# A change to a kernel

A Trainium2 kernel in raw Bass. Each change is traced through the code before it is run; then its result is given, and at the end why.

## The inputs

From the reference program:

~~~python
D_MODEL = 1024
BATCH = 1
SEQ = 2048
DEPTH = 1
DEC_BATCH = 8
DEC_SEQ = 16
PAST_LEN = 1024
CHUNK = 64
D_MIX = D_MODEL
D_A = D_MIX // 2
A_GROUPS = 4
A_GROUP_DIM = D_A // A_GROUPS
GMLP_CHUNK = 128
D_B = D_MIX - D_A
B_HEADS = 8
B_HEAD_DIM = D_B // B_HEADS
CONV_WIDTH = 4
LRU_C = 8.0
N_GROUPS = 4
EXPERTS_PER_GROUP = 8
N_EXPERTS = N_GROUPS * EXPERTS_PER_GROUP
TOP_K_INNER = 2
D_EXPERT = D_MODEL // 2
MOE_BLOCK = 128
EPS = 1e-6
kernel_name = "hymba_gmlp_rglru_hier_moe_stream_step"
~~~

The reference program's inputs, by name, type and shape:

~~~text
x_prompt: float32 [1, 2048, 1024]
x_sample: float32 [8, 16, 1024]
state_conv: float32 [1, 8, 3, 512]
state_rglru: float32 [1, 8, 512]
norm1_g: float32 [1, 1024]
w_in: float32 [1, 1024, 2048]
gmlp_ln_g: float32 [1, 512]
gmlp_ln_b: float32 [1, 512]
gmlp_w_s: float32 [1, 4, 128, 128]
gmlp_b_s: float32 [1, 4, 128]
conv_w: float32 [1, 4, 512]
conv_b: float32 [1, 512]
lru_w_a: float32 [1, 8, 64, 64]
lru_b_a: float32 [1, 8, 64]
lru_w_x: float32 [1, 8, 64, 64]
lru_b_x: float32 [1, 8, 64]
lru_lambda: float32 [1, 512]
w_out: float32 [1, 1024, 1024]
norm2_g: float32 [1, 1024]
router_group_w: float32 [1, 1024, 4]
router_group_b: float32 [1, 4]
router_expert_w: float32 [1, 1024, 32]
router_expert_b: float32 [1, 32]
expert_w_gate: float32 [1, 32, 1024, 512]
expert_w_up: float32 [1, 32, 1024, 512]
expert_w_down: float32 [1, 32, 512, 1024]
final_norm_g: float32 [1024]
~~~

## The kernel

This version passes the check below. Parts that the changes do not touch are left out, as marked.

~~~python
from contextlib import ExitStack
import concourse.bass as bass
from concourse import mybir
ALU = mybir.AluOpType
ACT = mybir.ActivationFunctionType
AX = mybir.AxisListType
F32 = mybir.dt.float32
U32 = mybir.dt.uint32
I32 = mybir.dt.int32
P = 128
D = 1024
KD = D // P
DA = 512
NC = DA // P
GT = 2
G = GT * P
SEQ = 2048
NPG = SEQ // G
STREAMS, FRAMES = 8, 16
NTOK = SEQ + STREAMS * FRAMES
NTILE = NTOK // P
TAPS = 4
NG, EPG = 4, 8
NE = NG * EPG
DE = 512
KE = DE // P
SIZES = (180, 156, 140, 132, 128)
CH = SIZES[0]
HF = CH // 2
CPE = -(-NTOK // CH)
SLOTS = CPE * CH
TMIN = 66
NW = NE + 1
NROW = NTOK + CH
EPS = 1e-6
GELU_C = 0.7978845608028654
BANKS = 8
BANK = 512
N_PAD = 96
FB = 8
class PsumJobs:
    def __init__(self, segments):
        self.first, self.per, self.where = {}, {}, {}
        done = [0] * BANKS
        for name, times, jobs in segments:
            per = [0] * BANKS
            for j, job in enumerate(jobs):
                self.where[name, job] = (j % BANKS, per[j % BANKS])
                per[j % BANKS] += 1
            self.first[name], self.per[name] = list(done), per
            done = [d + times * p for d, p in zip(done, per)]
    def bank(self, seg, job):
        return self.where[seg, job][0]
    def before(self, seg, it, job):
        b, u = self.where[seg, job]
        return it * self.per[seg][b] + (self.first[seg][b] + u)
# ... lines 57 to 66 left out
PAIRS = range(KD // 2)
JOBS = PsumJobs([
# ... lines 69 to 79 left out
def squares(g, what, t):
    if what == "in":
        if isinstance(g, int) and g == 0:
            return t
        return (g - 1) * 2 * GT + GT + t
    if isinstance(g, int) and g >= NPG - 1:
        return (NPG - 1) * 2 * GT + GT + 1 + (g - NPG + 1) * GT + t
    return g * 2 * GT + 2 * GT + t
def hymba_step(nc, a):
    with ExitStack() as ctx:
        def sb(name, shape, dt=F32):
            return ctx.enter_context(nc.sbuf_tensor(name, shape, dt))
        def sem(name):
            return ctx.enter_context(nc.semaphore(name))
        acc = nc.dram_tensor("acc_rows", [NROW, D], F32).ap()
        h2_rows = nc.dram_tensor("h2_rows", [NROW, D], F32).ap()
        table = nc.dram_tensor("slot_table", [NE * SLOTS + CH, 2], U32).ap()
        w_in = sb("w_in_sb", [P, KD * 2048])
        w_out = sb("w_out_sb", [P, KD * D])
        w_in_v = w_in[:].rearrange("p (k n) -> p k n", k=KD)
        w_out_v = w_out[:].rearrange("p (k n) -> p k n", k=KD)
        xa = sb("xa", [P, GT, D])
        xr = sb("xr", [P, GT, D])
# ... lines 103 to 107 left out
        ri = sb("ri", [P, 2, NC, G])
        aT = sb("aT", [P, NC, G])
        qT = sb("qT", [P, NC, G])
# ... lines 111 to 115 left out
        g1b = sb("g1b", [P, D])
# ... lines 117 to 126 left out
        before = sb("before", [P, P])
# ... lines 128 to 135 left out
        h0s = sb("h0s", [P, NC, STREAMS])
        mhalf = sb("mhalf", [P, NC])
        pad = sb("pad", [P, N_PAD])
        ssq = sb("ssq", [P, FB])
        rstd = sb("rstd", [P, FB])
        vst = sb("vst", [P, GT, NC, 6])
        vmv = sb("vmv", [P, GT, NC, 2])
        vrs = sb("vrs", [P, GT, NC])
# ... lines 144 to 162 left out
        whole = sb("whole", [P, NW])
# ... lines 164 to 169 left out
        over = by_size[:, 4]
# ... lines 171 to 173 left out
        plan = sb("plan", [1, 2 * P + len(SIZES)], I32)
        idx_in = sb("idx_in", [HF, 2, 2], U32)
        idx_out = sb("idx_out", [HF, 2, 2], U32)
        o = 0
        wg_e = w_in[:, o:o + KD * DE].rearrange("p (k f) -> p k f", k=KD)
        o += KD * DE
        wu_e = w_in[:, o:o + KD * DE].rearrange("p (k f) -> p k f", k=KD)
# ... lines 181 to 185 left out
        ysb = w_in[0:HF, o:o + 2 * D].rearrange("p (h d) -> p h d", h=2)
# ... lines 187 to 192 left out
        o += KE * CH
        yT = w_out[:, o:o + KD * CH].rearrange("p (k n) -> p k n", k=KD)
        tinit = aT[:].rearrange("p a b -> p (a b)")[:, 0:2 * CH].bitcast(U32).rearrange("p (n t) -> p n t", t=2)
        zrow = qT[:].rearrange("p a b -> p (a b)")
        fb = [w_in[:, b * D:(b + 1) * D] for b in range(FB)]
        fsq = [w_in[:, (FB + b) * D:(FB + b + 1) * D] for b in range(FB)]
        ps = [ctx.enter_context(nc.psum_tensor(f"ps{b}", [P, BANK], F32)) for b in range(BANKS)]
        psum_full = [sem(f"psum_full{b}") for b in range(BANKS)]
        psum_read = [sem(f"psum_read{b}") for b in range(BANKS)]
# ... lines 202 to 207 left out
        const_dve = sem("const_dve")
# ... lines 209 to 211 left out
        table_ready = sem("table_ready")
# ... lines 213 to 217 left out
        xn_ready = sem("xn_ready")
# ... lines 219 to 247 left out
        plan_ready = sem("plan_ready")
        w_loaded = [sem(f"w_loaded{i}") for i in range(4)]
        ix_loaded = sem("ix_loaded")
        io_loaded = sem("io_loaded")
        xg_loaded = sem("xg_loaded")
        sg_ready = sem("sg_ready")
        y_added = sem("y_added")
        moe_done = sem("moe_done")
        moe_carry = sem("moe_carry")
        fg_loaded = sem("fg_loaded")
        f_loaded = [sem(f"f_loaded{b}") for b in range(FB)]
        f_sq = sem("f_sq")
        f_link = sem("f_link")
        f_rs = sem("f_rs")
        f_ready = sem("f_ready")
        f_stored = [sem(f"f_stored{b}") for b in range(FB)]
        def wait(eng, s, value):
            if not (isinstance(value, int) and value <= 0):
                eng.wait_ge(s, value)
        def wait_full(eng, seg, it, job):
            eng.wait_ge(psum_full[JOBS.bank(seg, job)], JOBS.before(seg, it, job) + 1)
            return ps[JOBS.bank(seg, job)]
# ... lines 270 to 272 left out
        def wait_out(eng, seg, it, job):
            eng.wait_ge(psum_read[JOBS.bank(seg, job)], JOBS.before(seg, it, job) + 1)
        def full(seg, job):
            return psum_full[JOBS.bank(seg, job)]
        def read(seg, job):
            return psum_read[JOBS.bank(seg, job)]
        pads = iter(range(N_PAD))
        def carry(eng):
            n = next(pads)
            return eng.tensor_tensor(pad[:, n:n + 1], mhalf[:, 0:1], mhalf[:, 0:1], ALU.mult)
        N_CONST = 12
        def size_ends(eng):
            return [0] + [eng.value_load(plan[0:1, 2 * P + k:2 * P + k + 1], min_val=k + 1, max_val=P - 1)
                          for k in range(len(SIZES))]
        def pair(bank, size):
            return bank[:, 0:2 * CH].rearrange("p (k n) -> p k n", n=CH)[:, :, 0:size]
        block = ctx.enter_context(nc.Block())
        @block.sync
        def _(sp):
# ... lines 292 to 305 left out
            def load_w(lo):
                sp.dma_start(w_in_v[:, :, lo:lo + DA], win[:, :, lo:lo + DA]).then_inc(w1_loaded[lo // DA], 16)
# ... lines 308 to 339 left out
            for q in range(4):
                sp.dma_start(tv[q], tinit[0:NE * CPE // 4].rearrange("p n t -> p (n t)")).then_inc(table_ready, 16)
            sp.dma_start(table[NE * SLOTS:].rearrange("(a n) c -> a (n c)", a=1),
                         tinit[0:1].rearrange("p n t -> p (n t)")).then_inc(table_ready, 16)
            sp.wait_ge(const_dve, 3)
            for dst in (acc, h2_rows):
                for h in range(2):
                    r = NTOK + HF * h
                    sp.dma_start(dst[r:r + HF], zrow[0:HF]).then_inc(table_ready, 16)
            sp.dma_start(w_out_v, a["w_out"].rearrange("(k p) n -> p k n", p=P)).then_inc(const_w2, 16)
            def rows(dst, g, t):
                n = g * GT + t
                return dst[0:NTOK].rearrange("(n p) d -> n p d", p=P)[bass.ds(n, 1)].rearrange("a p d -> p (a d)")
            def group(seg, it, g, nxt, tiles):
                for t in range(nxt):
                    if t == 0:
                        wait_full(sp, seg, it, "xT3")
                    load_x(g + 2, t, xa, xa_loaded)
                for t in range(tiles):
                    wait_out(sp, seg, it, f"o{t}1")
                    sp.dma_start(rows(acc, g, t), xr[:, t]).then_inc(acc_stored[t], 16)
                for t in range(tiles):
                    sp.wait_ge(h2_ready[t], g + 1)
                    sp.dma_start(rows(h2_rows, g, t), (xa if seg == "last" else xr)[:, t]).then_inc(h2_stored[t], 16)
# ... lines 364 to 389 left out
            def weights(e, piece):
                wgd = a["w_gate"].rearrange("e (k p) f -> e p k f", p=P)
                wud = a["w_up"].rearrange("e (k p) f -> e p k f", p=P)
                wdd = a["w_down"].rearrange("e (f p) d -> e p f d", p=P)
                def at(x, lo, hi):
                    return x[bass.ds(e, 1)].rearrange("a p k f -> p (a k) f")[:, :, lo:hi]
                if piece < 2:
                    lo, hi = DE // 2 * piece, DE // 2 * (piece + 1)
                    sp.dma_start(wg_e[:, :, lo:hi], at(wgd, lo, hi)).then_inc(w_loaded[piece], 16)
                    sp.dma_start(wu_e[:, :, lo:hi], at(wud, lo, hi)).then_inc(w_loaded[piece], 16)
                else:
                    lo, hi = ((0, D - 2 * P), (D - 2 * P, D))[piece - 2]
                    sp.dma_start(wd_e[:, :, lo:hi], at(wdd, lo, hi)).then_inc(w_loaded[piece], 16)
            for piece in range(4):
                weights(0, piece)
            group("last", 0, NPG, 0, 1)
            wait_out(sp, "plan", 0, "plan")
            chunks = sp.value_load(plan[0:1, 2 * P + len(SIZES) - 1:2 * P + len(SIZES)], min_val=len(SIZES), max_val=P - 1)
            with sp.Fori(1, chunks) as q:
                e = sp.value_load(plan[0:1, bass.ds(q, 1)], min_val=0, max_val=NE - 1)
                for piece, job in enumerate(("gu1", "gu3", "y2", "y3")):
                    wait_full(sp, "chunk", q - 1, job)
                    weights(e, piece)
            sp.wait_ge(xn_ready, GT * NPG + 1)
            sp.dma_start(g1b[:], a["final_g"].broadcast_to([P, D])).then_inc(fg_loaded, 16)
            sp.wait_ge(moe_done, 1)
            def load_f(it, b):
                wait(sp, f_stored[b], 16 * it)
                sp.dma_start(fb[b], acc[0:NTOK].rearrange("(n p) d -> n p d", p=P)[bass.ds(it * FB + b, 1)]
                             .rearrange("a p d -> p (a d)")).then_inc(f_loaded[b], 16)
            for b in range(FB):
                load_f(0, b)
            with sp.Fori(1, NTILE // FB) as it:
                for b in range(FB):
                    load_f(it, b)
            load_f(NTILE // FB, 0)
            sp.wait_ge(state_out, 16 * (NC + 4))
            for t in range(GT):
                n = NPG + (t == 0)
                sp.wait_ge(acc_stored[t], 16 * n)
                sp.wait_ge(h2_stored[t], 16 * n)
            for b in range(FB):
                sp.wait_ge(f_stored[b], 16 * (NTILE // FB + (b == 0)))
        @block.gpsimd
        def _(pool):
            def made(ins, s=const_pool):
                ins.then_inc(s, 1)
            pool.nop().then_inc(pay_free, 1)
            nc.gpsimd.memset(ident[:], 0.0).then_inc(pool_link, 1)
            nc.gpsimd.memset(before[:], 1.0).then_inc(pool_link, 1)
            nc.gpsimd.memset(mhalf[:], -0.5).then_inc(pool_link, 1)
            pool.wait_ge(pool_link, 3)
# ... lines 442 to 478 left out
            def group(g, tiles, prev, ahead):
                for t in range(tiles):
                    pool.wait_ge(var_ready, g * GT + t + 1)
                    carry(pool)
                    nc.gpsimd.tensor_scalar(vrs[:, t], vmv[:, t, :, 1], EPS, None, ALU.add).then_inc(vrs_link, 1)
                    pool.wait_ge(vrs_link, g * GT + t + 1)
                    nc.gpsimd.tensor_tensor(vrs[:, t], vrs[:, t], mhalf[:], ALU.pow).then_inc(vrs_ready, 1)
                for t in range(ahead):
                    root(t, squares(g + 1, "in", t))
                for t in range(prev):
                    scatter((g - 1) * GT + t, t)
                for t in range(tiles):
                    root(GT + t, squares(g, "x1", t))
                if prev:
                    pool.wait_ge(scattered, 16 * 2 * GT * g)
                    pool.nop().then_inc(pay_free, 1)
            group(0, GT, 0, GT)
            pool.wait_ge(table_ready, 16 * 9)
            with pool.Fori(1, NPG - 1) as g:
                group(g, GT, GT, GT)
            group(NPG - 1, GT, GT, 1)
            group(NPG, 1, GT, 0)
            scatter(GT * NPG, 0)
            pool.wait_ge(scattered, 16 * 2 * NTILE)
            def load_index_at(row, dst, s):
                pool.dma_start(dst[:], table[bass.ds(row, CH)].rearrange("(p h) c -> p h c", h=2)).then_inc(s, 16)
            def gather():
                for h in range(2):
                    pool.indirect_dma_start(xg[:, h, :], None, h2_rows,
                                            bass.IndirectOffsetOnAxis(ap=idx_in[:, h, 0:1], axis=0)).then_inc(xg_loaded, 16)
            load_index_at(0, idx_in, ix_loaded)
            for t in range(GT):
                pool.wait_ge(h2_stored[t], 16 * (NPG + (t == 0)))
                pool.wait_ge(acc_stored[t], 16 * (NPG + (t == 0)))
            wait_full(pool, "last", 0, "o01")
# ... lines 514 to 516 left out
            chunks = pool.value_load(plan[0:1, 2 * P + len(SIZES) - 1:2 * P + len(SIZES)], min_val=len(SIZES), max_val=P - 1)
            def load_index(q, dst, s):
                row = pool.value_load(plan[0:1, bass.ds(q + P, 1)], min_val=0, max_val=NE * SLOTS)
                load_index_at(row, dst, s)
            pool.wait_ge(xg_loaded, 32)
            load_index(1, idx_in, ix_loaded)
            pool.wait_ge(ix_loaded, 32)
            wait_full(pool, "pre", 0, "xT3")
            gather()
            pool.nop().then_inc(moe_carry, 1)
            with pool.Fori(0, chunks) as q:
                load_index(q, idx_out, io_loaded)
                pool.wait_ge(xg_loaded, 32 * q + 64)
                load_index(q + 2, idx_in, ix_loaded)
                pool.wait_ge(ix_loaded, 16 * q + 48)
                wait_full(pool, "chunk", q, "xT3")
                pool.wait_ge(moe_carry, 2 * q + 1)
                carry(pool).then_inc(moe_carry, 1)
                gather()
                wait_out(pool, "chunk", q, "r10")
                wait_out(pool, "chunk", q, "r11")
                pool.wait_ge(io_loaded, 16 * q + 16)
                pool.wait_ge(moe_carry, 2 * q + 2)
                carry(pool).then_inc(moe_carry, 1)
                for h in range(2):
                    pool.indirect_dma_start(acc, bass.IndirectOffsetOnAxis(ap=idx_out[:, h, 0:1], axis=0),
                                            ysb[:, h, :], None, compute_op=ALU.add).then_inc(y_added, 16)
                pool.wait_ge(y_added, 32 * q + 32)
            pool.wait_ge(xg_loaded, 32 * chunks + 64)
            pool.nop().then_inc(moe_done, 1)
            def final(it, b):
                k = it * FB + b
                pool.wait_ge(f_sq, k + 2)
                carry(pool)
                nc.gpsimd.tensor_scalar(rstd[:, b:b + 1], ssq[:, b:b + 1], 1.0 / D, EPS, ALU.mult,
                                        ALU.add).then_inc(f_link, 1)
                pool.wait_ge(f_link, k + 1)
                nc.gpsimd.tensor_tensor(rstd[:, b:b + 1], rstd[:, b:b + 1], mhalf[:, 0:1], ALU.pow).then_inc(f_rs, 1)
            with pool.Fori(0, NTILE // FB) as it:
                for b in range(FB):
                    final(it, b)
            final(NTILE // FB, 0)
        @block.tensor
        def _(pe):
            def inputs(seg, it, tiles, have):
                n = tiles * P
                pe.wait_ge(xn_ready, have)
                for j in range(4):
                    bank = wait_free(pe, seg, it, f"xT{j}")
                    for kk in range(2):
                        for t in range(tiles):
                            mm = pe.transpose(bank[:, kk * n + t * P:kk * n + (t + 1) * P],
                                              xa[:, t, (2 * j + kk) * P:(2 * j + kk + 1) * P], ident[:])
                    mm.then_inc(full(seg, f"xT{j}"), 1)
# ... lines 571 to 664 left out
            inputs("start", 0, GT, GT)
            wait_out(pe, "start", 0, "xT3")
            group("first", 0, 0, GT, 0, GT)
            pe.wait_ge(const_dve, 4)
            with pe.Fori(1, NPG - 1) as g:
                group("loop", g - 1, g, GT, GT, GT)
            group("final", 0, NPG - 1, GT, GT, 1)
# ... lines 672 to 694 left out
            def chunk(q, size):
                for f in range(KE):
                    bank = wait_free(pe, "chunk", q, f"gu{f}")
                    if f % 2 == 0:
                        pe.wait_ge(w_loaded[f // 2], 32 * q + 32)
                    for m, w in enumerate((wg_e, wu_e)):
                        for k in range(KD):
                            mm = pe.matmul(bank[:, m * CH:m * CH + size], w[:, k, f * P:(f + 1) * P],
                                           xTm[:, k, :, 0:size // 2],
                                           start=(k == 0), stop=(k == KD - 1))
                    mm.then_inc(full("chunk", f"gu{f}"), 1)
                columns("chunk", q, q + 1, size)
                wait_out(pe, "chunk", q, f"gu{KE - 1}")
                for j in PAIRS:
                    bank = wait_free(pe, "chunk", q, f"y{j}")
                    if j == 0 or j == 3:
                        pe.wait_ge(w_loaded[2 + j // 3], 16 * q + 16)
                    for k in range(2):
                        d = (2 * j + k) * P
                        for f in range(KE):
                            mm = pe.matmul(bank[:, k * CH:k * CH + size], wd_e[:, f, d:d + P], hTm[:, f, 0:size],
                                           start=(f == 0), stop=(f == KE - 1))
                    mm.then_inc(full("chunk", f"y{j}"), 1)
                for i in range(2):
                    wait_out(pe, "chunk", q, f"y{1 + 2 * i}")
                    for h in range(2):
                        bank = wait_free(pe, "chunk", q, f"r{i}{h}")
                        for d in range(4):
                            at, n = h * (size // 2), max(size // 2, TMIN)
                            mm = pe.transpose(bank[0:n, d * P:(d + 1) * P], yT[:, 4 * i + d, at:at + n], ident[:])
                        mm.then_inc(full("chunk", f"r{i}{h}"), 1)
                wait_out(pe, "chunk", q, "xT3")
# ... lines 727 to 730 left out
        def _(act):
# ... lines 732 to 740 left out
            def square(src, col, n):
                wait(act, sq_ready, n)
                nc.scalar.activation(h2T[:].rearrange("p a b -> p (a b)"), src, ACT.Square,
                                     accum_out=ssq[:, col:col + 1]).then_inc(sq_ready, 1)
# ... lines 745 to 750 left out
            def group(seg, it, g, tiles, prev, ahead):
                n = tiles * P
                act.wait_ge(halo_ready, g + 1)
                for p in range(2):
                    if 0 < p <= prev:
                        h2_columns(seg, it, p - 1, g - 1, squares(g - 1, "x1", prev - 1) + 1)
                    bank = wait_full(act, seg, it, f"xb{p}")
                    if seg == "last":
                        for cc in range(2):
                            ins = nc.scalar.copy(xbs[:, 2 * p + cc, :, TAPS - 1:],
                                                 bank[:, cc * n:(cc + 1) * n].rearrange("p (s f) -> p s f", f=FRAMES))
                    else:
                        ins = nc.scalar.copy(xbT[:, 2 * p:2 * p + 2, TAPS - 1:],
                                             bank[:, 0:2 * n].rearrange("p (c n) -> p c n", c=2))
                    ins.then_inc(read(seg, f"xb{p}"), 1)
                if prev > 1:
                    h2_columns(seg, it, 1, g - 1, squares(g - 1, "x1", prev - 1) + 1)
                for c in range(NC):
                    bank = wait_full(act, seg, it, f"ga{c}")
                    for m in range(2):
                        ins = nc.scalar.activation(ri[:, m, c, 0:n], bank[:, m * n:(m + 1) * n], ACT.Sigmoid,
                                                   bias=nb[:, m, c:c + 1])
                    ins.then_inc(read(seg, f"ga{c}"), 1)
                for t in range(prev):
                    router_exp(t, g - 1)
                for t in range(ahead):
                    act.wait_ge(xa_loaded[t], 16 * g + 32)
                    square(xa[:, t], t, squares(g + 1, "in", t))
                if seg == "first":
                    act.wait_ge(table_ready, 16 * 9)
                    act.wait_ge(const_dve, 9)
                wait_out(act, seg, it, f"ga{NC - 1}")
                for c in range(NC):
                    nc.scalar.activation(aT[:, c, 0:n], ri[:, 0, c, 0:n], ACT.Exp, scale=nsp[:, c:c + 1])
                    nc.scalar.activation(ri[:, 0, c, 0:n], ri[:, 0, c, 0:n], ACT.Tanh, scale=nsp[:, c:c + 1])\
                        .then_inc(at_ready, 1)
                for p in range(2):
                    bank = wait_full(act, seg, it, f"gg{p}")
                    v = bank[:, 0:2 * n].rearrange("p (c n) -> p c n", c=2)
                    nc.scalar.copy(gS[:, 2 * p:2 * p + 2, 0:n], v)
                    nc.scalar.activation(gt[:, 2 * p:2 * p + 2, 0:n], v, ACT.Square)\
                        .then_inc(read(seg, f"gg{p}"), 1)
                act.wait_ge(gin_ready, g + 1)
                nc.scalar.activation(gt[:, :, 0:n], gt[:, :, 0:n], ACT.Tanh, scale=GELU_C).then_inc(gth_ready, 1)
                act.wait_ge(q_ready, g + 1)
                nc.scalar.activation(qT[:, :, 0:n], qT[:, :, 0:n], ACT.Sqrt, scale=-1.0).then_inc(gain_ready, 1)
                if ahead:
                    input_columns(seg, it, ahead)
                for t in range(tiles):
                    wait_out(act, seg, it, f"o{t}1")
                    square(xr[:, t], GT + t, squares(g, "x1", t))
# ... lines 802 to 805 left out
            act.wait_ge(conv_loaded, 16 * 6)
            nc.scalar.activation(lamt[:, 0], lam[:], ACT.Relu, scale=-1.0).then_inc(act_link, 1)
            nc.scalar.activation(lamt[:, 1], lam[:], ACT.Abs).then_inc(act_link, 1)
            act.wait_ge(act_link, 2)
            nc.scalar.activation(lamt[:, 1], lamt[:, 1], ACT.Exp, scale=-1.0).then_inc(act_link, 1)
            act.wait_ge(act_link, 3)
            act.wait_ge(const_dve, 4)
            nc.scalar.activation(lamt[:, 2], lamt[:, 1], ACT.Ln, bias=ones[:, 0:1]).then_inc(act_link, 1)
            group("first", 0, 0, GT, 0, GT)
            with act.Fori(1, NPG - 1) as g:
# ... lines 816 to 820 left out
            def x_columns(seg, q, size):
                for j in PAIRS:
                    bank = wait_full(act, seg, q, f"xT{j}")
                    both = bank[:, 0:2 * CH].rearrange("p (x n) -> p x n", n=HF)[:, :, 0:size // 2]
                    nc.scalar.copy(xTm[:, 2 * j:2 * j + 2].rearrange("p k h n -> p (k h) n")[:, :, 0:size // 2], both)\
                        .then_inc(read(seg, f"xT{j}"), 1)
            def chunk(q, size):
                for f in range(KE):
                    bank = wait_full(act, "chunk", q, f"gu{f}")
                    nc.scalar.activation(sg[:, f, 0:size], bank[:, 0:size], ACT.Silu).then_inc(sg_ready, 1)
                x_columns("chunk", q, size)
                act.wait_ge(io_loaded, 16 * q + 16)
                for i in range(2):
                    bank = wait_full(act, "chunk", q, f"r{i}0")
                    nc.scalar.activation(ysb[0:size // 2, 0, i * BANK:(i + 1) * BANK], bank[0:size // 2, :], ACT.Copy,
                                         scale=idx_out[0:size // 2, 0, 1:2].bitcast(F32)).then_inc(read("chunk", f"r{i}0"), 1)
            x_columns("pre", 0, CH)
            wait_out(act, "plan", 0, "plan")
            ends = size_ends(act)
            for k, size in enumerate(SIZES):
                with act.Fori(ends[k], ends[k + 1]) as q:
                    chunk(q, size)
            def final(it, b):
                act.wait_ge(f_loaded[b], 16 * it + 16)
                act.wait_ge(f_sq, it * FB + 1)
                nc.scalar.activation(fsq[b], fb[b], ACT.Square,
                                     accum_out=ssq[:, b:b + 1]).then_inc(f_sq, 1)
            def store(it, b):
                act.wait_ge(f_ready, it * FB + b + 1)
                act.dma_start(a["y"].rearrange("(n p) d -> n p d", p=P)[bass.ds(it * FB + b, 1)]
                              .rearrange("a p d -> p (a d)"), fb[b]).then_inc(f_stored[b], 16)
            act.nop().then_inc(f_sq, 1)
            with act.Fori(0, NTILE // FB) as it:
                for b in range(FB):
                    final(it, b)
                    if b >= 2:
                        store(it, b - 2)
                for b in range(FB - 2, FB):
                    store(it, b)
            final(NTILE // FB, 0)
            store(NTILE // FB, 0)
        @block.vector
        def _(dve):
            V = nc.vector
            def linked(s):
                state = [0, 0]
                def start(base):
                    state[0], state[1] = base, 0
                def link(ins):
                    state[1] += 1
                    ins.then_inc(s, 1)
                    dve.wait_ge(s, state[0] + state[1])
# ... lines 873 to 877 left out
            def input_rows(g, tiles):
                for t in range(tiles):
                    dve.wait_ge(rs_ready, squares(g, "in", t) + 1)
                    V.scalar_tensor_tensor(out=xa[:, t], in0=xa[:, t], scalar=rstd[:, t:t + 1], in1=g1b[:],
                                           op0=ALU.mult, op1=ALU.mult).then_inc(xn_ready, 1)
            V.memset(wgate[:], 0.0).then_inc(const_dve, 1)
            V.memset(wsTs[:], 0.0).then_inc(const_dve, 1)
            V.memset(zrow[:], 0.0).then_inc(const_dve, 1)
            V.memset(ones[:], 1.0).then_inc(const_dve, 1)
            V.memset(gl[:], -3.0e38).then_inc(const_dve, 1)
            V.memset(count[:], 0.0).then_inc(const_dve, 1)
            V.memset(hlast[:], 0.0).then_inc(const_dve, 1)
            V.memset(xbT[:, :, 0:TAPS - 1], 0.0).then_inc(halo_ready, 1)
            dve.wait_ge(const_dve, 7)
            dve.wait_ge(g1_loaded, 16)
            input_rows(0, GT)
            dve.wait_ge(conv_loaded, 16 * 6)
            dve.wait_ge(act_link, 4)
            V.tensor_tensor(lamt[:, 0], lamt[:, 0], lamt[:, 2], ALU.add).then_inc(const_dve, 1)
            dve.wait_ge(const_dve, 8)
            V.tensor_scalar(nsp[:], lamt[:, 0], -8.0, None, ALU.mult).then_inc(const_dve, 1)
            MAIN, CHOOSE, ASSIGN = 22, 13, 9
            def group(seg, it, g, tiles, prev, ahead):
# ... lines 901 to 942 left out
                    V.tensor_tensor(vn[:, t], vn[:, t], lnbb[:], ALU.add).then_inc(vn_ready, 1)
                wait_out(dve, seg, it, f"ga{NC - 1}")
                if seg == "first":
                    dve.wait_ge(table_ready, 16 * 9)
                iv, rv, av, qv = ri[:, 1, :, 0:n], ri[:, 0, :, 0:n], aT[:, :, 0:n], qT[:, :, 0:n]
                link(V.tensor_tensor(iv, iv, xcT[:, :, 0:n], ALU.mult))
                dve.wait_ge(at_ready, NC * g + NC)
# ... lines 950 to 1124 left out
            def chunk(q, size):
                for f in range(KE):
                    bank = ps[JOBS.bank("chunk", f"gu{f}")]
                    dve.wait_ge(sg_ready, KE * q + f + 1)
                    V.tensor_tensor(hTm[:, f, 0:size], bank[:, CH:CH + size], sg[:, f, 0:size], ALU.mult)\
                        .then_inc(read("chunk", f"gu{f}"), 1)
                for j in PAIRS:
                    bank = wait_full(dve, "chunk", q, f"y{j}")
                    V.tensor_copy(yT[:, 2 * j:2 * j + 2, 0:size], pair(bank, size)).then_inc(read("chunk", f"y{j}"), 1)
                dve.wait_ge(io_loaded, 16 * q + 16)
                for i in range(2):
                    bank = wait_full(dve, "chunk", q, f"r{i}1")
                    V.tensor_scalar(ysb[0:size // 2, 1, i * BANK:(i + 1) * BANK], bank[0:size // 2, :],
                                    idx_out[0:size // 2, 1, 1:2].bitcast(F32), None, ALU.mult)\
                        .then_inc(read("chunk", f"r{i}1"), 1)
            for k, size in enumerate(SIZES):
                with dve.Fori(ends[k], ends[k + 1]) as q:
                    chunk(q, size)
            dve.wait_ge(fg_loaded, 16)
            def final(it, b):
                dve.wait_ge(f_rs, it * FB + b + 1)
                V.scalar_tensor_tensor(out=fb[b], in0=fb[b], scalar=rstd[:, b:b + 1], in1=g1b[:],
                                       op0=ALU.mult, op1=ALU.mult).then_inc(f_ready, 1)
            with dve.Fori(0, NTILE // FB) as it:
                for b in range(FB):
                    final(it, b)
            final(NTILE // FB, 0)
def kernel(**inputs):
    import numpy as np
    import concourse.bacc as bacc
    from concourse.bass_utils import run_bass_kernel_spmd
    x = {n: np.ascontiguousarray(v) for n, v in inputs.items()}
    cols = lambda v: np.ascontiguousarray(v.reshape(-1, NC, P).transpose(2, 1, 0))
    arrays = {
        "x": np.concatenate([x["x_prompt"].reshape(SEQ, D), x["x_sample"].reshape(-1, D)]),
        "conv_state": cols(x["state_conv"][0].reshape(-1, DA)).reshape(P, NC, STREAMS, TAPS - 1),
        "h0": cols(x["state_rglru"][0]),
        "norm1_g": x["norm1_g"], "w_in": x["w_in"][0], "ln_g": x["gmlp_ln_g"], "ln_b": x["gmlp_ln_b"],
        "w_sT": np.ascontiguousarray(x["gmlp_w_s"][0].transpose(0, 2, 1)),
        "b_s": x["gmlp_b_s"][0].reshape(1, NC * P),
        "conv_w": cols(x["conv_w"][0]), "conv_b": cols(x["conv_b"])[:, :, 0].copy(),
        "lru_w": np.stack([x["lru_w_a"][0], x["lru_w_x"][0]]),
        "gate_b": np.stack([cols(x[n].reshape(1, DA))[:, :, 0] for n in ("lru_b_a", "lru_b_x")], axis=1),
        "lam": cols(x["lru_lambda"])[:, :, 0].copy(),
        "w_out": x["w_out"][0], "norm2_g": x["norm2_g"],
        "router_gw": x["router_group_w"][0], "router_ew": x["router_expert_w"][0],
        "router_b": np.concatenate([x["router_group_b"], x["router_expert_b"]], axis=1),
        "w_gate": x["expert_w_gate"][0], "w_up": x["expert_w_up"][0], "w_down": x["expert_w_down"][0],
        "final_g": x["final_norm_g"].reshape(1, D),
    }
    outs = {"y": (NTOK, D), "conv_p": (P, NC, TAPS - 1), "h_p": (P, NC), "v_s": (STREAMS * FRAMES, DA),
            "conv_s": (P, NC, STREAMS, TAPS - 1), "h_s": (P, NC, STREAMS)}
    nc = bacc.Bacc("TRN2", target_bir_lowering=False, num_devices=1)
    aps = {n: nc.dram_tensor(f"in_{n}", v.shape, F32, kind="ExternalInput").ap() for n, v in arrays.items()}
    aps |= {n: nc.dram_tensor(f"out_{n}", v, F32, kind="ExternalOutput").ap() for n, v in outs.items()}
    hymba_step(nc, aps)
    r = run_bass_kernel_spmd(nc, [{f"in_{n}": v for n, v in arrays.items()}], core_ids=[0]).results[0]
    y = r["out_y"]
    rows = lambda v: np.moveaxis(v, (1, 0), (-2, -1)).reshape(*v.shape[2:], DA)
    return (y[:SEQ].reshape(1, SEQ, D), y[SEQ:].reshape(STREAMS, FRAMES, D),
            rows(r["out_conv_p"]).reshape(1, 1, TAPS - 1, DA), rows(r["out_h_p"]).reshape(1, 1, DA),
            r["out_v_s"].reshape(1, STREAMS, FRAMES, DA), rows(r["out_conv_s"]).reshape(1, STREAMS, TAPS - 1, DA),
            rows(r["out_h_s"]).reshape(1, STREAMS, DA))
~~~

## The check

Each version is built for the chip and then run in the instruction-level simulator with its race detector on. The run must end, and the outputs must be finite and agree with the reference within bounds. A version can fail by a data race, a semaphore race, a deadlock, NaN or inf, wrong values, a read of memory that it has not written, or a refusal by the build. The simulator fills memory that was never written with NaN and refuses most reads of bytes that still belong to an earlier tile. The race detector takes semaphore waits and drains, with what follows from them, as order. Queue order serves between TensorE's matmuls and transposes, except in the row-tile case below; on another engine it does not order a compute instruction's write after an earlier compute instruction's read, whatever the distance. It also counts as data races, when nothing orders them, two engines on one PSUM bank and 32-partition quadrant, reads included; two matmuls from different row tiles of one tiling mode into one bank and quadrant; and two Pool instructions in which different Q7 cores both read or both write the same 16 partitions, the cores being counted from each operand's start partition. A wait on an engine's compute instruction covers its earlier compute instructions. Most reads of SBUF or PSUM bytes last written under another tensor's name are refused, padding included.

## Change 1, to the kernel above

~~~diff
--- before.py
+++ after.py
@@ -31,13 +31,12 @@
 SLOTS = CPE * CH
 TMIN = 66
 NW = NE + 1
-NROW = NTOK + CH
 EPS = 1e-6
 GELU_C = 0.7978845608028654
 BANKS = 8
 BANK = 512
 N_PAD = 96
-FB = 8
+RG = 4
 class PsumJobs:
     def __init__(self, segments):
         self.first, self.per, self.where = {}, {}, {}
@@ -91,8 +90,8 @@
             return ctx.enter_context(nc.sbuf_tensor(name, shape, dt))
         def sem(name):
             return ctx.enter_context(nc.semaphore(name))
-        acc = nc.dram_tensor("acc_rows", [NROW, D], F32).ap()
-        h2_rows = nc.dram_tensor("h2_rows", [NROW, D], F32).ap()
+        acc = nc.dram_tensor("acc_rows", [NTOK, D], F32).ap()
+        h2_rows = nc.dram_tensor("h2_rows", [NTOK, D], F32).ap()
         table = nc.dram_tensor("slot_table", [NE * SLOTS + CH, 2], U32).ap()
         w_in = sb("w_in_sb", [P, KD * 2048])
         w_out = sb("w_out_sb", [P, KD * D])
@@ -136,8 +135,8 @@
         h0s = sb("h0s", [P, NC, STREAMS])
         mhalf = sb("mhalf", [P, NC])
         pad = sb("pad", [P, N_PAD])
-        ssq = sb("ssq", [P, FB])
-        rstd = sb("rstd", [P, FB])
+        ssq = sb("ssq", [P, RG])
+        rstd = sb("rstd", [P, RG])
         vst = sb("vst", [P, GT, NC, 6])
         vmv = sb("vmv", [P, GT, NC, 2])
         vrs = sb("vrs", [P, GT, NC])
@@ -174,6 +173,8 @@
         plan = sb("plan", [1, 2 * P + len(SIZES)], I32)
         idx_in = sb("idx_in", [HF, 2, 2], U32)
         idx_out = sb("idx_out", [HF, 2, 2], U32)
+        idx_nx = sb("idx_nx", [HF, 2, 2], U32)
+        idx_y = sb("idx_y", [HF, 2, 2], U32)
         o = 0
         wg_e = w_in[:, o:o + KD * DE].rearrange("p (k f) -> p k f", k=KD)
         o += KD * DE
@@ -193,9 +194,9 @@
         o += KE * CH
         yT = w_out[:, o:o + KD * CH].rearrange("p (k n) -> p k n", k=KD)
         tinit = aT[:].rearrange("p a b -> p (a b)")[:, 0:2 * CH].bitcast(U32).rearrange("p (n t) -> p n t", t=2)
-        zrow = qT[:].rearrange("p a b -> p (a b)")
-        fb = [w_in[:, b * D:(b + 1) * D] for b in range(FB)]
-        fsq = [w_in[:, (FB + b) * D:(FB + b + 1) * D] for b in range(FB)]
+        part = xa[0:HF]
+        yfin = xr[0:HF]
+        junk = ri[:].rearrange("p a b c -> p (a b c)")[0:HF].rearrange("p (h d) -> p h d", h=2)
         ps = [ctx.enter_context(nc.psum_tensor(f"ps{b}", [P, BANK], F32)) for b in range(BANKS)]
         psum_full = [sem(f"psum_full{b}") for b in range(BANKS)]
         psum_read = [sem(f"psum_read{b}") for b in range(BANKS)]
@@ -248,19 +249,20 @@
         plan_ready = sem("plan_ready")
         w_loaded = [sem(f"w_loaded{i}") for i in range(4)]
         ix_loaded = sem("ix_loaded")
-        io_loaded = sem("io_loaded")
         xg_loaded = sem("xg_loaded")
         sg_ready = sem("sg_ready")
-        y_added = sem("y_added")
-        moe_done = sem("moe_done")
+        nx_loaded = sem("nx_loaded")
+        io_ready = sem("io_ready")
+        part_loaded = sem("part_loaded")
+        part_stored = sem("part_stored")
+        iy_ready = sem("iy_ready")
+        ysq_ready = sem("ysq_ready")
+        yms_ready = sem("yms_ready")
+        yrs_ready = sem("yrs_ready")
+        yfin_ready = sem("yfin_ready")
+        y_stored = sem("y_stored")
         moe_carry = sem("moe_carry")
         fg_loaded = sem("fg_loaded")
-        f_loaded = [sem(f"f_loaded{b}") for b in range(FB)]
-        f_sq = sem("f_sq")
-        f_link = sem("f_link")
-        f_rs = sem("f_rs")
-        f_ready = sem("f_ready")
-        f_stored = [sem(f"f_stored{b}") for b in range(FB)]
         def wait(eng, s, value):
             if not (isinstance(value, int) and value <= 0):
                 eng.wait_ge(s, value)
@@ -341,11 +343,6 @@
                 sp.dma_start(tv[q], tinit[0:NE * CPE // 4].rearrange("p n t -> p (n t)")).then_inc(table_ready, 16)
             sp.dma_start(table[NE * SLOTS:].rearrange("(a n) c -> a (n c)", a=1),
                          tinit[0:1].rearrange("p n t -> p (n t)")).then_inc(table_ready, 16)
-            sp.wait_ge(const_dve, 3)
-            for dst in (acc, h2_rows):
-                for h in range(2):
-                    r = NTOK + HF * h
-                    sp.dma_start(dst[r:r + HF], zrow[0:HF]).then_inc(table_ready, 16)
             sp.dma_start(w_out_v, a["w_out"].rearrange("(k p) n -> p k n", p=P)).then_inc(const_w2, 16)
             def rows(dst, g, t):
                 n = g * GT + t
@@ -412,24 +409,11 @@
                     weights(e, piece)
             sp.wait_ge(xn_ready, GT * NPG + 1)
             sp.dma_start(g1b[:], a["final_g"].broadcast_to([P, D])).then_inc(fg_loaded, 16)
-            sp.wait_ge(moe_done, 1)
-            def load_f(it, b):
-                wait(sp, f_stored[b], 16 * it)
-                sp.dma_start(fb[b], acc[0:NTOK].rearrange("(n p) d -> n p d", p=P)[bass.ds(it * FB + b, 1)]
-                             .rearrange("a p d -> p (a d)")).then_inc(f_loaded[b], 16)
-            for b in range(FB):
-                load_f(0, b)
-            with sp.Fori(1, NTILE // FB) as it:
-                for b in range(FB):
-                    load_f(it, b)
-            load_f(NTILE // FB, 0)
             sp.wait_ge(state_out, 16 * (NC + 4))
             for t in range(GT):
                 n = NPG + (t == 0)
                 sp.wait_ge(acc_stored[t], 16 * n)
                 sp.wait_ge(h2_stored[t], 16 * n)
-            for b in range(FB):
-                sp.wait_ge(f_stored[b], 16 * (NTILE // FB + (b == 0)))
         @block.gpsimd
         def _(pool):
             def made(ins, s=const_pool):
@@ -493,7 +477,7 @@
                     pool.wait_ge(scattered, 16 * 2 * GT * g)
                     pool.nop().then_inc(pay_free, 1)
             group(0, GT, 0, GT)
-            pool.wait_ge(table_ready, 16 * 9)
+            pool.wait_ge(table_ready, 16 * 5)
             with pool.Fori(1, NPG - 1) as g:
                 group(g, GT, GT, GT)
             group(NPG - 1, GT, GT, 1)
@@ -505,8 +489,10 @@
             def gather():
                 for h in range(2):
                     pool.indirect_dma_start(xg[:, h, :], None, h2_rows,
-                                            bass.IndirectOffsetOnAxis(ap=idx_in[:, h, 0:1], axis=0)).then_inc(xg_loaded, 16)
+                                            bass.IndirectOffsetOnAxis(ap=idx_in[:, h, 0:1], axis=0),
+                                            bounds_check=NTOK - 1, oob_is_err=False).then_inc(xg_loaded, 16)
             load_index_at(0, idx_in, ix_loaded)
+            load_index_at(0, idx_nx, nx_loaded)
             for t in range(GT):
                 pool.wait_ge(h2_stored[t], 16 * (NPG + (t == 0)))
                 pool.wait_ge(acc_stored[t], 16 * (NPG + (t == 0)))
@@ -518,44 +504,62 @@
             def load_index(q, dst, s):
                 row = pool.value_load(plan[0:1, bass.ds(q + P, 1)], min_val=0, max_val=NE * SLOTS)
                 load_index_at(row, dst, s)
+            def carried(n):
+                pool.wait_ge(moe_carry, n)
+                carry(pool).then_inc(moe_carry, 1)
             pool.wait_ge(xg_loaded, 32)
             load_index(1, idx_in, ix_loaded)
             pool.wait_ge(ix_loaded, 32)
             wait_full(pool, "pre", 0, "xT3")
             gather()
+            for h in range(2):
+                load_index_at(0, idx_y, y_stored)
+            pool.nop().then_inc(yrs_ready, 1)
             pool.nop().then_inc(moe_carry, 1)
             with pool.Fori(0, chunks) as q:
-                load_index(q, idx_out, io_loaded)
+                pool.wait_ge(nx_loaded, 16 * q + 16)
+                carried(5 * q + 1)
+                nc.gpsimd.tensor_copy(idx_out[:], idx_nx[:]).then_inc(io_ready, 1)
+                pool.wait_ge(io_ready, q + 1)
+                carried(5 * q + 2)
+                for h in range(2):
+                    pool.indirect_dma_start(part[:, h, :], None, acc,
+                                            bass.IndirectOffsetOnAxis(ap=idx_out[:, h, 0:1], axis=0),
+                                            bounds_check=NTOK - 1, oob_is_err=False).then_inc(part_loaded, 16)
+                load_index(q + 1, idx_nx, nx_loaded)
                 pool.wait_ge(xg_loaded, 32 * q + 64)
                 load_index(q + 2, idx_in, ix_loaded)
                 pool.wait_ge(ix_loaded, 16 * q + 48)
                 wait_full(pool, "chunk", q, "xT3")
-                pool.wait_ge(moe_carry, 2 * q + 1)
-                carry(pool).then_inc(moe_carry, 1)
+                carried(5 * q + 3)
                 gather()
-                wait_out(pool, "chunk", q, "r10")
-                wait_out(pool, "chunk", q, "r11")
-                pool.wait_ge(io_loaded, 16 * q + 16)
-                pool.wait_ge(moe_carry, 2 * q + 2)
-                carry(pool).then_inc(moe_carry, 1)
+                for i in range(2):
+                    for h in range(2):
+                        wait_out(pool, "chunk", q, f"r{i}{h}")
+                carried(5 * q + 4)
                 for h in range(2):
                     pool.indirect_dma_start(acc, bass.IndirectOffsetOnAxis(ap=idx_out[:, h, 0:1], axis=0),
-                                            ysb[:, h, :], None, compute_op=ALU.add).then_inc(y_added, 16)
-                pool.wait_ge(y_added, 32 * q + 32)
+                                            ysb[:, h, :], None,
+                                            bounds_check=NTOK - 1, oob_is_err=False).then_inc(part_stored, 16)
+                pool.wait_ge(y_stored, 32 * q + 32)
+                pool.wait_ge(ysq_ready, 2 * q + 3)
+                carried(5 * q + 5)
+                nc.gpsimd.tensor_copy(idx_y[:], idx_out[:]).then_inc(iy_ready, 1)
+                nc.gpsimd.tensor_scalar(rstd[0:HF, 0:2], ssq[0:HF, 0:2], 1.0 / D, EPS, ALU.mult,
+                                        ALU.add).then_inc(yms_ready, 1)
+                pool.wait_ge(yms_ready, q + 1)
+                nc.gpsimd.tensor_tensor(rstd[0:HF, 0:2], rstd[0:HF, 0:2], mhalf[0:HF, 0:2], ALU.pow).then_inc(yrs_ready, 1)
+                pool.wait_ge(iy_ready, q + 1)
+                pool.wait_ge(yfin_ready, 2 * q + 2)
+                carried(5 * q + 6)
+                for h in range(2):
+                    pool.indirect_dma_start(a["y"], bass.IndirectOffsetOnAxis(ap=idx_y[:, h, 0:1], axis=0),
+                                            yfin[:, h, :], None,
+                                            bounds_check=NTOK - 1, oob_is_err=False).then_inc(y_stored, 16)
+                pool.wait_ge(part_stored, 32 * q + 32)
             pool.wait_ge(xg_loaded, 32 * chunks + 64)
-            pool.nop().then_inc(moe_done, 1)
-            def final(it, b):
-                k = it * FB + b
-                pool.wait_ge(f_sq, k + 2)
-                carry(pool)
-                nc.gpsimd.tensor_scalar(rstd[:, b:b + 1], ssq[:, b:b + 1], 1.0 / D, EPS, ALU.mult,
-                                        ALU.add).then_inc(f_link, 1)
-                pool.wait_ge(f_link, k + 1)
-                nc.gpsimd.tensor_tensor(rstd[:, b:b + 1], rstd[:, b:b + 1], mhalf[:, 0:1], ALU.pow).then_inc(f_rs, 1)
-            with pool.Fori(0, NTILE // FB) as it:
-                for b in range(FB):
-                    final(it, b)
-            final(NTILE // FB, 0)
+            pool.wait_ge(nx_loaded, 16 * chunks + 16)
+            pool.wait_ge(y_stored, 32 * chunks + 32)
         @block.tensor
         def _(pe):
             def inputs(seg, it, tiles, have):
@@ -665,7 +669,7 @@
             inputs("start", 0, GT, GT)
             wait_out(pe, "start", 0, "xT3")
             group("first", 0, 0, GT, 0, GT)
-            pe.wait_ge(const_dve, 4)
+            pe.wait_ge(const_dve, 3)
             with pe.Fori(1, NPG - 1) as g:
                 group("loop", g - 1, g, GT, GT, GT)
             group("final", 0, NPG - 1, GT, GT, 1)
@@ -777,8 +781,8 @@
                     act.wait_ge(xa_loaded[t], 16 * g + 32)
                     square(xa[:, t], t, squares(g + 1, "in", t))
                 if seg == "first":
-                    act.wait_ge(table_ready, 16 * 9)
-                    act.wait_ge(const_dve, 9)
+                    act.wait_ge(table_ready, 16 * 5)
+                    act.wait_ge(const_dve, 8)
                 wait_out(act, seg, it, f"ga{NC - 1}")
                 for c in range(NC):
                     nc.scalar.activation(aT[:, c, 0:n], ri[:, 0, c, 0:n], ACT.Exp, scale=nsp[:, c:c + 1])
@@ -809,7 +813,7 @@
             act.wait_ge(act_link, 2)
             nc.scalar.activation(lamt[:, 1], lamt[:, 1], ACT.Exp, scale=-1.0).then_inc(act_link, 1)
             act.wait_ge(act_link, 3)
-            act.wait_ge(const_dve, 4)
+            act.wait_ge(const_dve, 3)
             nc.scalar.activation(lamt[:, 2], lamt[:, 1], ACT.Ln, bias=ones[:, 0:1]).then_inc(act_link, 1)
             group("first", 0, 0, GT, 0, GT)
             with act.Fori(1, NPG - 1) as g:
@@ -829,36 +833,20 @@
                     bank = wait_full(act, "chunk", q, f"gu{f}")
                     nc.scalar.activation(sg[:, f, 0:size], bank[:, 0:size], ACT.Silu).then_inc(sg_ready, 1)
                 x_columns("chunk", q, size)
-                act.wait_ge(io_loaded, 16 * q + 16)
-                for i in range(2):
-                    bank = wait_full(act, "chunk", q, f"r{i}0")
-                    nc.scalar.activation(ysb[0:size // 2, 0, i * BANK:(i + 1) * BANK], bank[0:size // 2, :], ACT.Copy,
-                                         scale=idx_out[0:size // 2, 0, 1:2].bitcast(F32)).then_inc(read("chunk", f"r{i}0"), 1)
+                for h in range(2):
+                    for i in range(2):
+                        wait_out(act, "chunk", q, f"r{i}{h}")
+                    act.wait_ge(ysq_ready, 2 * q + 1 + h)
+                    act.wait_ge(yrs_ready, q + 1)
+                    nc.scalar.activation(junk[0:size // 2, h], ysb[0:size // 2, h], ACT.Square,
+                                         accum_out=ssq[0:size // 2, h:h + 1]).then_inc(ysq_ready, 1)
+            act.nop().then_inc(ysq_ready, 1)
             x_columns("pre", 0, CH)
             wait_out(act, "plan", 0, "plan")
             ends = size_ends(act)
             for k, size in enumerate(SIZES):
                 with act.Fori(ends[k], ends[k + 1]) as q:
                     chunk(q, size)
-            def final(it, b):
-                act.wait_ge(f_loaded[b], 16 * it + 16)
-                act.wait_ge(f_sq, it * FB + 1)
-                nc.scalar.activation(fsq[b], fb[b], ACT.Square,
-                                     accum_out=ssq[:, b:b + 1]).then_inc(f_sq, 1)
-            def store(it, b):
-                act.wait_ge(f_ready, it * FB + b + 1)
-                act.dma_start(a["y"].rearrange("(n p) d -> n p d", p=P)[bass.ds(it * FB + b, 1)]
-                              .rearrange("a p d -> p (a d)"), fb[b]).then_inc(f_stored[b], 16)
-            act.nop().then_inc(f_sq, 1)
-            with act.Fori(0, NTILE // FB) as it:
-                for b in range(FB):
-                    final(it, b)
-                    if b >= 2:
-                        store(it, b - 2)
-                for b in range(FB - 2, FB):
-                    store(it, b)
-            final(NTILE // FB, 0)
-            store(NTILE // FB, 0)
         @block.vector
         def _(dve):
             V = nc.vector
@@ -882,19 +870,18 @@
                                            op0=ALU.mult, op1=ALU.mult).then_inc(xn_ready, 1)
             V.memset(wgate[:], 0.0).then_inc(const_dve, 1)
             V.memset(wsTs[:], 0.0).then_inc(const_dve, 1)
-            V.memset(zrow[:], 0.0).then_inc(const_dve, 1)
             V.memset(ones[:], 1.0).then_inc(const_dve, 1)
             V.memset(gl[:], -3.0e38).then_inc(const_dve, 1)
             V.memset(count[:], 0.0).then_inc(const_dve, 1)
             V.memset(hlast[:], 0.0).then_inc(const_dve, 1)
             V.memset(xbT[:, :, 0:TAPS - 1], 0.0).then_inc(halo_ready, 1)
-            dve.wait_ge(const_dve, 7)
+            dve.wait_ge(const_dve, 6)
             dve.wait_ge(g1_loaded, 16)
             input_rows(0, GT)
             dve.wait_ge(conv_loaded, 16 * 6)
             dve.wait_ge(act_link, 4)
             V.tensor_tensor(lamt[:, 0], lamt[:, 0], lamt[:, 2], ALU.add).then_inc(const_dve, 1)
-            dve.wait_ge(const_dve, 8)
+            dve.wait_ge(const_dve, 7)
             V.tensor_scalar(nsp[:], lamt[:, 0], -8.0, None, ALU.mult).then_inc(const_dve, 1)
             MAIN, CHOOSE, ASSIGN = 22, 13, 9
             def group(seg, it, g, tiles, prev, ahead):
@@ -943,7 +930,7 @@
                     V.tensor_tensor(vn[:, t], vn[:, t], lnbb[:], ALU.add).then_inc(vn_ready, 1)
                 wait_out(dve, seg, it, f"ga{NC - 1}")
                 if seg == "first":
-                    dve.wait_ge(table_ready, 16 * 9)
+                    dve.wait_ge(table_ready, 16 * 5)
                 iv, rv, av, qv = ri[:, 1, :, 0:n], ri[:, 0, :, 0:n], aT[:, :, 0:n], qT[:, :, 0:n]
                 link(V.tensor_tensor(iv, iv, xcT[:, :, 0:n], ALU.mult))
                 dve.wait_ge(at_ready, NC * g + NC)
@@ -1131,24 +1118,24 @@
                 for j in PAIRS:
                     bank = wait_full(dve, "chunk", q, f"y{j}")
                     V.tensor_copy(yT[:, 2 * j:2 * j + 2, 0:size], pair(bank, size)).then_inc(read("chunk", f"y{j}"), 1)
-                dve.wait_ge(io_loaded, 16 * q + 16)
+                dve.wait_ge(io_ready, q + 1)
+                dve.wait_ge(part_loaded, 32 * q + 32)
                 for i in range(2):
-                    bank = wait_full(dve, "chunk", q, f"r{i}1")
-                    V.tensor_scalar(ysb[0:size // 2, 1, i * BANK:(i + 1) * BANK], bank[0:size // 2, :],
-                                    idx_out[0:size // 2, 1, 1:2].bitcast(F32), None, ALU.mult)\
-                        .then_inc(read("chunk", f"r{i}1"), 1)
+                    for h in range(2):
+                        bank = wait_full(dve, "chunk", q, f"r{i}{h}")
+                        V.scalar_tensor_tensor(out=ysb[0:size // 2, h, i * BANK:(i + 1) * BANK], in0=bank[0:size // 2, :],
+                                                     scalar=idx_out[0:size // 2, h, 1:2].bitcast(F32),
+                                                     in1=part[0:size // 2, h, i * BANK:(i + 1) * BANK], op0=ALU.mult, op1=ALU.add)\
+                            .then_inc(read("chunk", f"r{i}{h}"), 1)
+                dve.wait_ge(yrs_ready, q + 2)
+                dve.wait_ge(y_stored, 32 * q + 32)
+                for h in range(2):
+                    V.scalar_tensor_tensor(out=yfin[0:size // 2, h], in0=ysb[0:size // 2, h], scalar=rstd[0:size // 2, h:h + 1],
+                                           in1=g1b[0:size // 2], op0=ALU.mult, op1=ALU.mult).then_inc(yfin_ready, 1)
+            dve.wait_ge(fg_loaded, 16)
             for k, size in enumerate(SIZES):
                 with dve.Fori(ends[k], ends[k + 1]) as q:
                     chunk(q, size)
-            dve.wait_ge(fg_loaded, 16)
-            def final(it, b):
-                dve.wait_ge(f_rs, it * FB + b + 1)
-                V.scalar_tensor_tensor(out=fb[b], in0=fb[b], scalar=rstd[:, b:b + 1], in1=g1b[:],
-                                       op0=ALU.mult, op1=ALU.mult).then_inc(f_ready, 1)
-            with dve.Fori(0, NTILE // FB) as it:
-                for b in range(FB):
-                    final(it, b)
-            final(NTILE // FB, 0)
 def kernel(**inputs):
     import numpy as np
     import concourse.bacc as bacc
~~~

### Trace

1. Hunks in order.
- Constants: `NROW` goes, `FB` becomes `RG = 4`.
- `acc` and `h2_rows` shrink to `[NTOK, D]`, and `ssq`, `rstd` to `[P, 4]`.
- New `idx_nx`, `idx_y` are `[90, 2, 2]` U32. `zrow`, `fb`, `fsq` are replaced by `part` (on `xa`), `yfin` (on `xr`) and `junk` (on `ri`).
- Semaphores: `io_loaded`, `y_added`, `moe_done` and the `f_*` set go. The `nx/io/part/iy/ysq/yms/yrs/yfin/y_stored` set arrives.
- SP: the zero-row stores and the whole final load loop go.
- Pool: `table_ready` count 9 to 5, bounded gathers, a rewritten chunk loop, final norm folded in.
- PE, ACT, DVE: `const_dve` counts drop by one.
- ACT chunk: evacuation of `r{i}0` is replaced by a Square of `ysb`; `final` and `store` go.
- DVE chunk: four `r` evacuations add `part`, then `yfin` is written. `dve.wait_ge(fg_loaded, 16)` moves ahead of the chunk loops.

2. Constant counts. The removed `zrow` memset was third. `ones` is now increment 3, so PE and ACT waits of 3 cover it; `hlast` is 6; the `lamt` add is 7; `nsp` is 8. The waits 3, 6, 7, 8 match. For `table_ready`, four `tv[q]` stores and one tail store give 5 × 16, which the new `16 * 5` meets. The removed SP wait on `const_dve` guarded only `zrow`.

3. Padding slots. Is an index of NTOK or more harmless now? The old tables pointed padding at the dump rows above NTOK, and those lines are unchanged. Each acc, h2 and y indirect DMA now has `bounds_check=NTOK - 1, oob_is_err=False`, so such rows are skipped. The skipped lanes of `part` keep old `xa` bytes, which are finite and written under the same name. The placement of `xg` is left out.

4. Column counts. Printed `square` calls use `col` t or GT + t, at most 3, so `RG = 4` suffices. `rstd[0:HF, 0:2]` reads `ssq` rows beyond `size // 2`; those were written over 128 partitions by the earlier squares. `ri` holds 2 × 4 × 256 = 2048 elements per partition, exactly `junk`'s 2 × 1024.

5. Chunk handshake on Pool, values by hand. The nop makes `moe_carry` 1. At q = 0, `carried(1)` to `carried(5)` raise it to 6, and q = 1 begins with `carried(6)`. `nx_loaded` reaches 16 before the copy, and `io_ready` 1 before the next `idx_nx` load. In a middle trip, q = 7, the waits are `nx_loaded` 128, `io_ready` 8, `part_stored` 256. At the end, `16 * chunks + 16` counts the initial load and one per trip.

6. Square and root. ACT's nop makes `ysq_ready` 1. At q = 0 the Squares wait for 1 and 2 and leave 3, which Pool awaits as `2 * q + 3`. `yrs_ready` is 1 from Pool's nop, which admits the Squares; the pow makes it 2, and DVE waits for `q + 2`. ACT at q = 1 waits for 2, so the `ssq` readers are finished.

7. Buffer reuse in the chunk loop. Could DVE at q + 1 overwrite `ysb` while the scatter still reads it? DVE waits for `io_ready` q + 2, whose copy follows `pool.wait_ge(part_stored, 32 * q + 32)`. ACT's Square of `ysb` is covered too, since Pool waited for `ysq_ready`. `part` is refilled only after Pool has waited for all four `r` evacuations. `yfin` is protected by DVE's `y_stored` wait. Each acc gather follows the previous acc scatter's completion.

8. Seed of `y_stored`. Two loads, `for h in range(2): load_index_at(0, idx_y, y_stored)`, each write all of `idx_y`, with no wait between them. The Trainium skill's DMA page says that two DMAs through one engine or queue are not ordered without a completion wait. The bytes are identical, so the value cannot go wrong, but a detector that compares DMA writes could report this pair. It stays open as a possible race.

9. Final gain. SP's order is: load expert 0's pieces, `group("last", ...)`, wait for the plan, then `with sp.Fori(1, chunks) as q:`. Only after that loop come `sp.wait_ge(xn_ready, GT * NPG + 1)` and the `g1b` load with `.then_inc(fg_loaded, 16)`. This is the only printed increment of `fg_loaded`. What does SP's loop need? At q = 1 it executes `wait_full(sp, "chunk", q - 1, job)` for gu1, gu3, y2 and y3 of chunk 0.

10. Who produces y2 of chunk 0? PE, in `chunk(0, size)`, first executes `wait_out(pe, "chunk", q, f"gu{KE - 1}")`, that is, gu3's read increment. That comes only from DVE, in `V.tensor_tensor(hTm[:, f, 0:size], ...).then_inc(read("chunk", f"gu{f}"), 1)`, inside DVE's `chunk`.

11. DVE now meets `dve.wait_ge(fg_loaded, 16)` before `for k, size in enumerate(SIZES)`. So DVE waits for SP's `g1b` load, SP waits for PE's y2 of chunk 0, and PE waits for DVE's gu3 evacuation. Before the change, DVE reached this wait only after all its chunks, so SP's loop could finish first.

12. Could the loop be empty and break the cycle? `chunks` is loaded with `min_val=len(SIZES)`, which is 5, so q = 1 always runs. Could another engine release a member? Pool stalls at `wait_out` on r00 and ACT at its own `wait_out` on r00; both depend on DVE. No schedule breaks the cycle, with `fg_loaded` at 0.

13. Weighing. The cycle SP to PE to DVE to SP is certain, closed by printed lines, and met in chunk 0. The double `idx_y` load is issued slightly earlier and would be named first only if the detector counts two same-queue DMA writes of identical bytes; it is the lesser candidate. The forecast is a hang with the chunk loop unable to get past its gate and up evacuations.

Verdict before the run: it deadlocks (chance of passing: 3 in 100).

### Result

The version failed with a data race.

~~~text
RaceCondition: Single-core race (core 0)
WRITE(idx_y) without proper synchronization with prior op WRITE(idx_y) that updates y_stored to 16, but this WRITE only waited on y_stored >= 0. Both are SDMA packets (numbered per (queue, engine) ring, over the whole run, in the order their producers registered them): prior is packets on SWDGE queue 0 (qPoolDynamic) engines 0,1,2,3,4,5,6,7,8,9,10,11,12,13,14 (#41 on engine 0); current is packets on SWDGE queue 0 (qPoolDynamic) engines 0,1,2,3,4,5,6,7,8,9,10,11,12,13,14 (#42 on engine 0): same ring (engine 0), but no packet from #41 up to (not including) #42 carries DMB or WB, and a bit on the [cut]
Prior Instruction I-572 :  PL DMACopy out=[dt.uint32@idx_y_set:[[4, 90], [1, 4]]] in=[dt.uint32@slot_table_set:[[4, 90], [1, 4]]] queue=qPoolDynamic mode=Copy oob_is_err=True cce_op=AluOpType.bypass single_packet=False ant_dge_precooked=False  update:S[y_stored]+=16
Current Instruction I-573 :  PL DMACopy out=[dt.uint32@idx_y_set:[[4, 90], [1, 4]]] in=[dt.uint32@slot_table_set:[[4, 90], [1, 4]]] queue=qPoolDynamic mode=Copy oob_is_err=True cce_op=AluOpType.bypass single_packet=False ant_dge_precooked=False  update:S[y_stored]+=16
~~~

## Trying a fix

Step 8 found it: I-572 and I-573 are the two `idx_y` seeding loads, and the second waited only on `y_stored >= 0`. A completion wait must separate them, with the 32 counts kept. Steps 9 to 12 name a hidden deadlock: `fg_loaded` must come before SP's chunk loop.

~~~diff
--- before.py
+++ after.py
@@ -403,4 +403,6 @@
             wait_out(sp, "plan", 0, "plan")
             chunks = sp.value_load(plan[0:1, 2 * P + len(SIZES) - 1:2 * P + len(SIZES)], min_val=len(SIZES), max_val=P - 1)
+            sp.wait_ge(xn_ready, GT * NPG + 1)
+            sp.dma_start(g1b[:], a["final_g"].broadcast_to([P, D])).then_inc(fg_loaded, 16)
             with sp.Fori(1, chunks) as q:
                 e = sp.value_load(plan[0:1, bass.ds(q, 1)], min_val=0, max_val=NE - 1)
@@ -408,6 +410,4 @@
                     wait_full(sp, "chunk", q - 1, job)
                     weights(e, piece)
-            sp.wait_ge(xn_ready, GT * NPG + 1)
-            sp.dma_start(g1b[:], a["final_g"].broadcast_to([P, D])).then_inc(fg_loaded, 16)
             sp.wait_ge(state_out, 16 * (NC + 4))
             for t in range(GT):
@@ -515,4 +515,5 @@
             for h in range(2):
                 load_index_at(0, idx_y, y_stored)
+                pool.wait_ge(y_stored, 16 * h + 16)
             pool.nop().then_inc(yrs_ready, 1)
             pool.nop().then_inc(moe_carry, 1)
~~~

The waits for 16 and 32 order the second `idx_y` write after the first, and the later counts of `y_stored` stay as they were. With the `g1b` load ahead of SP's loop, its wait on `xn_ready` needs only the prompt and sample phase, so DVE can enter chunk 0. The remaining risk is a fault that the early stop hid: stale lanes of `xg`, whose placement is left out, or the bounded indirect copies. Chance of passing: 70 in 100.

The patched version passed the check.

The run confirms that the two waits on `y_stored` answer the report, and that with the `g1b` load ahead of SP's loop the run ends; neither hunk was tested alone, and the patched version was not run on a chip. The patch orders the pair that the check reported. On a chip the two waits change no value, since both loads write the same bytes; the moved `g1b` load is the part that removes a fault which a chip would meet. The patch gives up the overlap of the two seeding loads. Only the wait for 16 orders the second `idx_y` write after the first. The second wait, for 32, orders more than this pair needs, since later waits already ask for that count.

## Why change 1 failed

The deciding rule is in the check and on the Trainium skill's DMA page: sharing a ring does not order two writes; a completion wait does. Before the change there was neither `idx_y` nor a `y_stored` to seed.

The pair would not harm a chip: both copies take the same rows of `table`, whose scatters Pool has already awaited, and `idx_y` is next touched after `pool.wait_ge(y_stored, 32 * q + 32)`. The cycle of steps 9 to 12 would hang simulator and chip alike; no run showed it.

The trace in hindsight. Step 8 found the exact pair but left it open, and step 13 ranked it below the hang, "only if the detector counts two same-queue DMA writes of identical bytes". The check as printed takes semaphore waits and drains as order, names queue order as serving between TensorE's matmuls and transposes, and says nothing of comparing values. With no wait between the two loads, the report was to be expected.

Step 13 also misjudged which fault comes first. Pool issues both loads before `with pool.Fori(0, chunks) as q:`, and they wait on nothing that DVE's chunk work supplies: they follow `wait_full(pool, "pre", 0, "xT3")` and the second `gather()`. A hang shows only once every engine has stopped.

Steps 9 to 12 trace a cycle that follows from the printed lines, which the patched version also removes. The counts in steps 2 and 6 hold on recount, but step 5 miscounts `moe_carry`. A trip calls `carried` six times, from `5 * q + 1` to `5 * q + 6`, so q = 0 leaves 7, not 6, while q = 1 begins by waiting for 6. The waits therefore never stall for good, but they fall one further behind the count with each trip. The patched version keeps these lines and passes, so they are not what failed here.

To carry over. When two DMAs write, check that their destinations are disjoint or that a completion wait orders them, even where they serve only to seed a semaphore's count; identical data does not excuse the overlap to this detector. Where a race before a loop and a hang inside it both follow from the code, expect the race to be reported first.
